# A change to a kernel

A Trainium2 kernel in raw Bass. Each change is traced through the code before it is run; then its result is given, and at the end why.

## The inputs

From the reference program:

~~~python
D_MODEL = 1024
BATCH = 1
SEQ = 128
DEPTH = 2
DEC_BATCH = 1
DEC_SEQ = 256
PAST_LEN = 128
GRID_W = 64
HEAD_DIM = 64
ATTN_HEADS = 8
ATTN_KV_HEADS = 2
ATTN_GROUP = ATTN_HEADS // ATTN_KV_HEADS
DIFF_HEADS = 4
DIFF_QK_DIM = 2 * HEAD_DIM
DIFF_V_DIM = 2 * HEAD_DIM
RWKV_HEADS = 8
RWKV_HEAD_DIM = 64
BRANCH_WIDTH = 512
W_LORA = 64
A_LORA = 64
G_LORA = 128
D_FF = 2816
Q_BLOCK = 128
N_BRANCH = 3
N_MOD = 9
ROPE_THETA = 10000.0
ROPE_AXIS_DIM = HEAD_DIM // 2
DEEPNORM_ALPHA = (2.0 * DEPTH) ** 0.25
DEEPNORM_BETA = (8.0 * DEPTH) ** -0.25
LN_EPS = 1e-5
RMS_EPS = 1e-6
RWKV_GN_EPS = 64e-5
A_Q_W = ATTN_HEADS * HEAD_DIM
A_KV_W = ATTN_KV_HEADS * HEAD_DIM
B_QK_W = DIFF_HEADS * DIFF_QK_DIM
B_V_W = DIFF_HEADS * DIFF_V_DIM
C_IN_W = 3 * BRANCH_WIDTH + 2 * W_LORA + 2 * A_LORA + G_LORA
IN_SPLITS = (N_BRANCH * D_MODEL, A_Q_W, A_KV_W, A_KV_W, B_QK_W, B_QK_W, B_V_W, C_IN_W)
IN_WIDTH = sum(IN_SPLITS)
kernel_name = 'hybrid_flow_prefix_trunk'
~~~

The reference program's inputs, by name, type and shape:

~~~text
x_prompt: float32 [1, 128, 1024]
x_sample: float32 [1, 256, 1024]
cache_attn_k: float32 [1, 2, 2, 128, 64]
cache_attn_v: float32 [1, 2, 2, 128, 64]
cache_diff_k: float32 [1, 2, 4, 128, 128]
cache_diff_v: float32 [1, 2, 4, 128, 128]
state_rwkv: float32 [1, 2, 2, 8, 64, 64]
c: float32 [1, 1024]
c_ctx: float32 [1024]
w_mod: float32 [2, 1024, 9216]
b_mod: float32 [2, 9216]
ln_g: float32 [2, 3, 1024]
ln_b: float32 [2, 3, 1024]
ffn_w_in: float32 [2, 2, 1024, 5632]
ffn_w_out: float32 [2, 2, 2816, 1024]
w_in: float32 [2, 1024, 7296]
qk_norm_g: float32 [2, 2, 64]
diff_lambda: float32 [2, 4, 64]
diff_subln_g: float32 [2, 128]
rwkv_mu: float32 [2, 1920]
rwkv_w0: float32 [2, 2, 512]
rwkv_w2: float32 [2, 2, 64, 512]
rwkv_a0: float32 [2, 2, 512]
rwkv_a2: float32 [2, 2, 64, 512]
rwkv_g2: float32 [2, 128, 512]
rwkv_k_k: float32 [2, 512]
rwkv_k_a: float32 [2, 512]
rwkv_r_k: float32 [2, 8, 64]
rwkv_gn_g: float32 [2, 512]
rwkv_gn_b: float32 [2, 512]
w_up: float32 [2, 3, 512, 1024]
w_out: float32 [2, 1024, 1024]
~~~

## The kernel

This version passes the check below. Parts that the changes do not touch are left out, as marked.

~~~python
import math
from contextlib import ExitStack
import numpy as np
import concourse.bass as bass
from concourse import mybir
ALU = mybir.AluOpType
ACT = mybir.ActivationFunctionType
AX_X = mybir.AxisListType.X
F32 = mybir.dt.float32
F32R = mybir.dt.float32r
D = 1024
KD = D // 128
# ... lines 13 to 33 left out
C_BLOCKS = 15
# ... lines 35 to 38 left out
NQ = TOK // CH
# ... lines 40 to 195 left out
    after = [first + -(-inner * (i + 1) // steps) for i in range(steps)]
# ... lines 197 to 199 left out
def build(nc, I, O):
# ... lines 201 to 211 left out
    with glob:
        def sb(name, shape, dt=F32, ctx=glob):
            return ctx.enter_context(nc.sbuf_tensor(name, shape, dt))
        def sem(name):
            sems.append(glob.enter_context(nc.semaphore(name)))
            return sems[-1]
# ... lines 218 to 251 left out
        eps, half = lam[:, 8:12], lam[:, 12:12 + 2 * NQ].rearrange("p (d q) -> p d q", d=2)
# ... lines 253 to 274 left out
        with ExitStack() as mix:
            cmix = sb("cmix", [128, C_BLOCKS, TOK], ctx=mix)
# ... lines 277 to 302 left out
            with ExitStack() as ph:
# ... lines 304 to 310 left out
                ar = sb("ar", [128, 2, 2, NQ, 2, CH], ctx=ph)
# ... lines 312 to 321 left out
                sg = sb("sg", [128, 2, TOK], ctx=ph)
                aa = sb("aa", [128, 2, TOK], ctx=ph)
                cs = sb("cs", [128, 2, TOK], ctx=ph)
                zi = sb("zi", [128, 2, TOK], ctx=ph)
                eh = sb("eh", [128, 2, 2, NQ], ctx=ph)
                gg = sb("gg", [128, 2, 2, NQ], ctx=ph)
                gnr = sb("gnr", [128, NCH, 2], ctx=ph)
                sp = sb("sp", [128, 4, CH], ctx=ph)
                spo = sb("spo", [128, 2, CH], ctx=ph)
                sld = sb("sld", [128, 2, NB, CH], ctx=ph)
                ksq = (guc[:, 0, :], guc[:, 1, :], tl[:, 0:NQ, :].rearrange("p q s -> p (q s)"),
                       tl[:, NQ:2 * NQ, :].rearrange("p q s -> p (q s)"))
                rn = ln_st[:, :].rearrange("p (c h) -> p c h", c=NCH)
        out_hi = xm_lo
        brc_hi, brc_lo = xm_hi[:, 0:NB, :], xm_hi[:, NB:2 * NB, :]
        grs, xts, btoks, ktoks = (gr2, gr), (xt2, xt), (btok2, btok), (ktok2, ktok)
        acc = [glob.enter_context(nc.psum_tensor(f"acc{i}", [128, 512], F32)) for i in range(ACC)]
        pb = [glob.enter_context(nc.psum_tensor(f"pb{i}", [128, 512], F32)) for i in range(4)]
        raw_in = [sem(f"raw_in{i}") for i in range(RAW)]
        hi_done, lo_done, chunk_used = sem("hi_done"), sem("lo_done"), sem("chunk_used")
        acc_free = [sem(f"acc_free{i}") for i in range(ACC)]
        mod_in = [sem(f"mod_in{i}") for i in range(MODR)]
        modx_in = [sem(f"modx_in{i}") for i in range(MODR)]
        mod_done = sem("mod_done")
        mod_row, mod_t = sem("mod_row"), sem("mod_t")
        dch, ach, pch = sem("dve_chain"), sem("act_chain"), sem("pool_chain")
        par_in, par_t, par_done = sem("par_in"), sem("par_t"), sem("par_done")
        xf_ready, xhi_ready, xm_ready, scaled = sem("xf_ready"), sem("xhi_ready"), sem("xm_ready"), sem("scaled")
        cond_ready, hhi_done, h_ready = sem("cond_ready"), sem("hhi_done"), sem("h_ready")
        d_ready, sq_ready, sq_used = (sem(n) for n in ("d_ready", "sq_ready", "sq_used"))
        tile_sum, tok_sums, stat_ready, spread_t = (sem(n) for n in ("tile_sum", "tok_sums", "stat_ready", "spread_t"))
        var_ready, std_done, n_ready, x_ready = (sem(n) for n in ("var_ready", "std_done", "n_ready", "x_ready"))
        lam_in, lam_b, lam_dot, lam_exp, lam_done = (sem(n) for n in ("lam_in", "lam_b", "lam_dot", "lam_exp", "lam_done"))
        pads, cin_ready, csum_ready, cmix_ready = (sem(n) for n in ("pads", "cin_ready", "csum_ready", "cmix_ready"))
        qsq_ready, qn_ready = sem("qsq_ready"), sem("qn_ready")
        rms_sums, rms_std, rms_inv, rms_spread = (sem(n) for n in ("rms_sums", "rms_std", "rms_inv", "rms_spread"))
        rot_done, rope_ready, swap_done, swap_ready = (sem(n) for n in ("rot_done", "rope_ready", "swap_done", "swap_ready"))
        cache_in, kt_done, kc_ready = (sem(n) for n in ("cache_in", "kt_done", "kc_ready"))
        vt_done, kout_t, kout_ready, kv_out = (sem(n) for n in ("vt_done", "kout_t", "kout_ready", "kv_out"))
        scored, max_done, exp_done, probs_ready = (sem(n) for n in ("scored", "max_done", "exp_done", "probs_ready"))
        probs_t, probs_t_ready, weighted_done = (sem(n) for n in ("probs_t", "probs_t_ready", "weighted_done"))
        tile_read, branch_hi, branch_ready = (sem(n) for n in ("tile_read", "branch_hi", "branch_ready"))
        sub_sq, sub_done = sem("sub_sq"), sem("sub_done")
        sig_done, gated, merged_done, merged_hi = (sem(n) for n in ("sig_done", "gated", "merged_done", "merged_hi"))
        lora_in, lora_act, vtok_t, vtok_ready = (sem(n) for n in ("lora_in", "lora_act", "vtok_t", "vtok_ready"))
        kk_sq, kk_ms, kk_std, rn_ready, rn_t, kk_ready = (
            sem(n) for n in ("kk_sq", "kk_ms", "kk_std", "rn_ready", "rn_t", "kk_ready"))
        lora_decay, decay_done, lora_rate, rate_done, sg_ready = (
            sem(n) for n in ("lora_decay", "decay_done", "lora_rate", "rate_done", "sg_ready"))
# ... lines 371 to 377 stand in the diff
        state_in, state_t, sp_ready = (sem(n) for n in ("state_in", "state_t", "sp_ready"))
        r_done, r_ready, sa_done, sas_ready = (sem(n) for n in ("r_done", "r_ready", "sa_done", "sas_ready"))
        sn_done, o_done, o_read = (sem(n) for n in ("sn_done", "o_done", "o_read"))
        spo_ready, spo_t, snew_ready, st_out = (sem(n) for n in ("spo_ready", "spo_t", "snew_ready", "st_out"))
        gn_mean, gn_moved, gn_taken, gn_var, gnr_ready, gnr_t, key_part = (
            sem(n) for n in ("gn_mean", "gn_moved", "gn_taken", "gn_var", "gnr_ready", "gnr_t", "key_part"))
        bonus_in, bonus_sum, bonus_read, out_gate, out_done = (
            sem(n) for n in ("bonus_in", "bonus_sum", "bonus_read", "out_gate", "out_done"))
        brc_hi_s, brc_ready = sem("brc_hi_done"), sem("brc_ready")
        init_in, x_in, init_t, init_done, y_t, y_done, y_rest, y_out = (
            sem(n) for n in ("init_in", "x_in", "init_t", "init_done", "y_t", "y_done", "y_rest", "y_out"))
        def linker(eng, chain):
            count = {}
            def done(ins, s):
                count[s.name] = count.get(s.name, 0) + 1
                ins.then_inc(s, 1)
                eng.wait_ge(s, count[s.name])
            def link(ins):
                done(ins, chain)
            def freed(ins, key):
                ins.then_inc(free_sem(key), 1)
                wait_freed(eng, key)
            return link, done, freed
        def early_bank(m):
            return pb[(m + 2) % 4]
        def lx_bank(n, d):
            return pb[d + 2 * (1 - n % 2)]
        def u_bank(n, d):
            return pb[d + 2 * (n % 2)]
        def gbank(key):
            if key == ("w", 0) or key == ("w", 1):
                return early_bank(key[1])
            return acc[group_no[key] % ACC]
        def wait_group(eng, key):
            eng.wait_ge(chunk_used, group_end[key] + 1)
        def free_sem(key):
            return acc_free[group_no[key] % ACC]
        def wait_freed(eng, key):
            eng.wait_ge(free_sem(key), group_no[key] // ACC + 1)
        in_layer = 2 * (NQUAD - PRE_Q)
        def cond_at(j, k):
            return condW[:, k, 30 - 2 * j:62 - 2 * j]
        def pre_slot(p):
            return modw[:, p % MODR, :, :] if p < MODR or p >= 2 * MODR else modx[:, p % MODR, :, :]
        def pre_sem(p):
            return mod_in[p % MODR] if p < MODR or p >= 2 * MODR else modx_in[p % MODR]
        def pre_count(p, inside):
            if MODR <= p < 2 * MODR:
                return 16
# ... lines 427 to 574 left out
        with nc.Fori(0, DEPTH, hint_back_edge=True) as l:
# ... lines 576 to 603 left out
            with nc.Block() as block:
# ... lines 605 to 705 left out
                def _(pe):
# ... lines 707 to 726 left out
                    def project(key, base=None, step=None, half=None, tile=xm_tile):
                        open_chunk(key)
                        open_group(key)
                        for k in range(KD):
# ... lines 731 to 734 left out
                            if half is not None and k == 4:
                                half()
# ... lines 737 to 836 left out
                    def up(br, mp, hi, lo, half=None):
                        key = ("u", br, mp)
                        open_chunk(key)
                        for e in range(2):
                            gk = ("u", br, 2 * mp + e)
                            open_group(gk)
                            if half is not None and e == 1:
                                half()
# ... lines 845 to 982 left out
                    def filler(key, half):
# ... lines 984 to 988 left out
                        elif key[0] == "u":
                            if key[2] == 0:
                                pe.wait_ge(branch_ready, NB)
                            up(*key[1:], br_hi, br_lo, half)
                        else:
                            project(key, half=half)
# ... lines 995 to 1001 left out
                        for key in fillers[u]:
                            if second is not None and key[0] not in ("rot", "vt"):
                                filler(key, lambda: turn(units[u - 1], 1))
                                second = None
                            else:
                                filler(key, None)
                        assert second is None
                        if u >= 2 and units[u - 2]["last"] and units[u - 2]["tile"] >= NB:
                            sub_spread_out(units[u - 2])
                        if u >= 1:
                            weigh(units[u - 1])
                    def quads(out, lhs, rhs, start, stop, cross=False):
                        for i, hp in enumerate(HALVES):
                            mm = pe.matmul(out[HALVES[1 - i] if cross else hp], lhs[hp], rhs[hp], start=start, stop=stop,
                                           skip_group_check=True)
                        return mm
                    def turn_vtok(j):
                        for q in range(NQ):
                            mm = quads(pb[j][:, q * CH:(q + 1) * CH], cmix[:, 8 + j, q * CH:(q + 1) * CH], id64, True, True)
                        mm.then_inc(vtok_t, 1)
                    def key_sums():
                        for j in range(NB):
                            pe.wait_ge(kk_sq, j + 1)
                            for c in range(NCH):
                                mm = pe.matmul(pb[2][:, 2 * NB * c + 2 * j:2 * NB * c + 2 * j + 2], ksq[j][:, c * 128:(c + 1) * 128],
                                               heads2, start=True, stop=True)
                        mm.then_inc(kk_ms, 1)
                    def prepare_norm(j):
                        pe.wait_ge(rn_ready, 1)
                        if j >= 1:
                            pe.wait_ge(rate_done, 2 * j + 1)
                        expand(acc[1] if j >= 1 else pb[3], rn, 2 * j).then_inc(rn_t, 1)
                    def prepare_decay(j, d):
                        if j == 0:
                            bank = pb[d]
                        else:
                            bank = (acc[3], pb[1])[d]
                            if d == 1 and j >= 2:
                                pe.wait_ge(xt_ready, 2 * (NL + 1) * (j - 1))
                            elif d == 0 and j >= 3:
                                pe.wait_ge(out_done, j - 2)
                        pe.matmul(bank[:, 0:TOK], lora_w[HALVES[d], j * 128:(j + 1) * 128], cmix[HALVES[d], 12, :],
                                  start=True, stop=True).then_inc(lora_decay, 1)
                    def prepare_rate(j, d):
                        if j == 0:
                            pe.wait_ge(decay_done, d + 1)
                        bank = pb[d] if j == 0 else acc[1 - d]
                        pe.matmul(bank[:, 0:TOK], lora_a[HALVES[d], j * 128:(j + 1) * 128], cmix[HALVES[d], 13, :],
                                  start=True, stop=True).then_inc(lora_rate, 1)
                    def gram(j, p):
# ... lines 1052 to 1057 stand in the diff
                            pe.wait_ge(decay_done, 2 * j + 4)
                        elif j == 0:
                            pe.wait_ge(vtok_ready, NB)
                        else:
                            pe.wait_ge(xt_ready, 2 * (NL + 1) * j - 3 + p)
                        for e in range(2):
                            q = (2 * p + e) % NQ
                            for i in range(2):
                                at = e * 4 * CH + i * 2 * CH
                                mm = quads(bank[:, at:at + 2 * CH], (bt, kt)[i][:, d, q * CH:(q + 1) * CH],
                                           ar[:, j % 2, d, q, :, :].rearrange("p a t -> p (a t)"), True, True)
                        mm.then_inc(gram_done, 1)
                    def turn_tok(j, d, i):
                        k = 2 * d + i
                        if k >= 1:
                            pe.wait_ge(tok_ready, 4 * j + k)
                        elif j + 1 < NB:
                            pe.wait_ge(decay_done, 2 * j + 3)
                        else:
                            pe.wait_ge(out_done, j - 1)
                        for q in range(NQ):
                            mm = quads(acc[3][:, q * CH:(q + 1) * CH], (bt, kt)[i][:, d, q * CH:(q + 1) * CH], id64, True, True)
                        mm.then_inc(tok_t, 1)
                    def turn_start(j, d):
                        pe.wait_ge(gram_read, 6 * j + 3 + 3 * d)
                        pe.wait_ge(xt0_ready, 2 * j + d + 1)
                        for q in range(NQ):
                            mm = quads(pb[d][:, q * CH:(q + 1) * CH], xts[j % 2][:, NQ * d + q, :], id64, True, True)
                            if d == 1:
                                mm = quads(pb[3][:, q * CH:(q + 1) * CH], id64, xts[j % 2][:, NQ + q, :], True, True, True)
                        mm.then_inc(xi_t, 1)
                    def lx_ready(j, n, d):
                        pe.wait_ge(ltm_ready, 2 * NL * j + 2 * (n - 1) + d + 1)
                        pe.wait_ge(xi_ready, 2 * NL * j + 2 * (n - 1) + d + 1)
                    def u_ready(j, n, d):
                        pe.wait_ge(tl_ready, 2 * NL * j + 2 * (n - 1) + d + 1)
                        pe.wait_ge(xt_ready, 2 * (NL + 1) * j + 2 * (n - 1) + d + 1)
                        if n == 1:
                            pe.wait_ge(gram_read, 6 * j + 5 + d)
                    def lx_quads(n, d, q):
                        return quads(lx_bank(n, d)[:, q * CH:(q + 1) * CH], ltm[:, NQ * d + q, :], xi[:, NQ * d + q, :],
                                     True, True, d == 1)
                    def u_quads(j, n, d, q):
                        return quads(u_bank(n, d)[:, q * CH:(q + 1) * CH], xts[j % 2][:, NQ * d + q, :], tl[:, NQ * d + q, :],
                                     True, True, d == 1)
                    def ut_quads(j, n, d, q):
                        out, cross = lx_bank(n, d)[:, q * CH:(q + 1) * CH], n == NL and d == 1
                        if cross:
                            quads(out, id64, xts[j % 2][:, NQ * d + q, :], True, False, True)
                        return quads(out, tl[:, NQ * d + q, :], xts[j % 2][:, NQ * d + q, :], not cross, True, cross)
# ... lines 1108 to 1144 left out
                    def scan_right(j, i):
# ... lines 1146 to 1150 left out
                        for s, d, q in held:
                            mm = quads(slot(acc[0], s), ar[:, j % 2, d, q, 0, :], sp[:, s, :], False, True)
# ... lines 1153 to 1166 left out
                        for s, d, q in held:
                            quads(slot(acc[2], q), sp[:, s, :], ar[:, j % 2, d, q, 1, :], False, False)
# ... lines 1169 to 1210 left out
                    def tile_gate(j):
                        pe.wait_ge(bonus_read, j + 1)
                        pe.matmul(acc[3][:, 0:TOK], lora_g[:, j * 128:(j + 1) * 128], cmix[:, 14, :], start=True, stop=True
# ... lines 1214 to 1358 left out
                def _(act):
# ... lines 1360 to 1470 left out
                    done(act.activation(cmix[:, 12, :], cmix[:, 12, :], ACT.Tanh), lora_act)
                    done(act.activation(cmix[:, 14, :], cmix[:, 14, :], ACT.Sigmoid), lora_act)
# ... lines 1473 to 1475 left out
                        if t >= 3:
                            act.wait_ge(weighted_done, turn_unit[t - 3] + 1)
                        done(act.activation(pT[:, t % 3, :, :].rearrange("p k t -> p (k t)")[:, 0:w], pb[2][:, 0:w], ACT.Copy
                                       ), probs_t_ready)
                    def exps(un):
                        w = 128 if un["c"] == 0 else TOK
                        for n, _ in un["sets"]:
                            act.wait_ge(max_done, n + 1)
                            if n >= 4:
                                act.wait_ge(probs_t, set_turn[n - 4] + 1)
                            done(act.activation(pr[:, n % 4, 0:w], pb[n % 2][:, 0:w], ACT.Exp, scale=SCALE,
                                           bias=st[:, n % 4, 1:2], accum_out=st[:, n % 4, 2:3]), exp_done)
                    def finish_a(un):
                        act.wait_ge(weighted_done, un["u"] + 1)
                        done(act.activation(br_hi[:, un["tile"], :], pb[3][:, 0:TOK], ACT.Copy), branch_hi)
                    def sub_square(un):
                        act.wait_ge(tile_read, un["tile"] - NB + 1)
                        done(act.activation(t1[:, :], t2[:, :], ACT.Square), sub_sq)
                    def sub_root(un):
                        act.wait_ge(rms_sums, 5 + un["tile"] - NB + 1)
                        done(act.activation(rsub[:, :], pb[3][:, 0:NCH], ACT.Sqrt, scale=1.0 / 128, bias=eps[:, 1:2]), rms_std)
                    def sub_high(un):
                        k = un["tile"] - NB
                        if k == 0:
                            act.wait_ge(chunk_used, chunk_no[("u", 0, KD // 2 - 1)] + 1)
                        act.wait_ge(sub_done, k + 1)
                        done(act.activation(br_hi[:, k, :], t2[:, :], ACT.Copy), branch_hi)
                    for u, un in enumerate(units):
                        if u >= 1:
                            copy_turned(units[u - 1])
                        exps(un)
                        sub = u >= 2 and units[u - 2]["last"] and units[u - 2]["tile"] >= NB
                        if sub:
                            sub_root(units[u - 2])
                        for key in fillers[u]:
                            if key[0] not in ("rot", "vt"):
                                ahead(key)
                        if 1 <= u <= NB * NCH:
                            copy_turned(units[u - 1], 1)
                        for key in fillers[u]:
                            if key[0] == "g":
                                take(key)
                        if sub:
                            sub_high(units[u - 2])
                        if u >= 1 and units[u - 1]["last"]:
                            (finish_a if un["tile"] <= NB and units[u - 1]["tile"] < NB else sub_square)(units[u - 1])
                    copy_turned(units[-1])
                    def prepare_decay(g):
                        j, d = g // 2, g % 2
# ... lines 1525 to 1530 stand in the diff
                    def prepare_rate(g):
                        j, d = g // 2, g % 2
                        act.wait_ge(lora_rate, g + 1)
                        if g >= 2:
                            act.wait_ge(ab_ready, g - 1)
                        bank = acc[1 - d] if j >= 1 else pb[d]
                        done(act.activation(aa[:, d, :], bank[:, 0:TOK], ACT.Tanh, scale=0.5,
                                            bias=half_bias[:, 8 + 4 * d + j:9 + 4 * d + j]), rate_done)
                    def key_factor(g):
                        j, d = g // 2, g % 2
                        done(act.activation(kt[:, d, :], aa[:, d, :], ACT.Identity, scale=small[:, 12 + j:13 + j],
                                            bias=small[:, 8 + j:9 + j]), key_part)
                    def prepare_square(j):
                        done(act.activation(ksq[j], cmix[:, 4 + j, :], ACT.Square, scale=par[:, 151 + j:152 + j]), kk_sq)
                    def prepare_roots():
                        act.wait_ge(kk_ms, 1)
                        done(act.activation(rn[:, :, :].rearrange("p c h -> p (c h)"), pb[2][:, 0:2 * NB * NCH], ACT.Sqrt,
                                            bias=eps[:, 3:4]), kk_std)
                    def take_vtok(j):
                        act.wait_ge(vtok_t, j + 1)
                        done(act.activation(vtok[:, j, :, :].rearrange("p q v -> p (q v)"), pb[j][:, 0:TOK], ACT.Copy), vtok_ready)
                    def exp_reads(g):
                        d = g % 2
                        act.wait_ge(z_ready, g + 1)
                        link(act.activation((cs, sg)[d][:, d, :], zi[:, d, :], ACT.Exp, scale=-KAPPA))
                    def exp_writes(g):
                        d = g % 2
                        mine = (sg, cs)[d][:, d, :]
                        link(act.activation(mine, mine, ACT.Exp, scale=-KAPPA))
                    def exp_keys(g):
                        d = g % 2
                        link(act.activation(zi[:, d, :], zi[:, d, :], ACT.Exp, scale=KAPPA))
                    def exp_halves(g):
                        j, d = g // 2, g % 2
                        done(act.activation(eh[:, j % 2, d, :], half[:, d, :], ACT.Exp, scale=-KAPPA), exps_done)
                    def gram(j, p):
                        n, bank = 6 * j + p, pb[(p + 2) % 4]
                        if j >= 1 and p == 0:
                            act.wait_ge(ltm_ready, 2 * NL * j)
                        act.wait_ge(gram_done, n + 1)
                        done(act.activation(lt[:, 2 * p:2 * p + 2, :],
                                            bank[:, :].rearrange("p (u c) -> p u c", u=2)[:, :, 0:CH], ACT.Copy), lt_ready)
                    def copy_tok(j, d, i):
                        act.wait_ge(tok_t, 4 * j + 2 * d + i + 1)
                        done(act.activation((btoks, ktoks)[i][j % 2][:, NQ * d:NQ * d + NQ, :].rearrange("p q k -> p (q k)"),
                                            acc[3][:, 0:TOK], ACT.Copy), tok_ready)
                    def level_lx(j, n, d):
                        act.wait_ge(tl_done, 2 * NL * j + 2 * (n - 1) + d + 1)
                        done(act.activation(tl[:, NQ * d:NQ * d + NQ, :].rearrange("p q s -> p (q s)"), lx_bank(n, d)[:, 0:TOK], ACT.Copy
                                       ), tl_ready)
# ... lines 1581 to 1744 left out
                def _(pool):
# ... lines 1746 to 1772 left out
                        pool.wait_ge(tok_sums, 2 * s + 1)
                        pool.wait_ge(sq_ready, KD * s + 2)
                        done(add(sqs, sq[:, 0, :], sq[:, 1, :]), sq_used)
                        for m in (2, 3):
                            pool.wait_ge(sq_ready, KD * s + m + 1)
                            done(add(sqs, sqs, sq[:, m, :]), sq_used)
                        wait_freed(pool, keyf(5))
                        link(add(xs, x[:, 4, :], x[:, 5, :]))
                        for m in (4, 5):
                            pool.wait_ge(sq_ready, KD * s + m + 1)
                            link(add(sqs, sqs, sq[:, m - 4, :]))
                        wait_freed(pool, keyf(6))
                        link(add(xs, xs, x[:, 6, :]))
                        pool.wait_ge(sq_ready, KD * s + 7)
                        done(add(sqs, sqs, sq[:, 2, :]), tile_sum)
                    scale_x()
                    norm_adds(0, lambda m: ("o", 0, m))
                    low(1)
                    done(pool.memset(cin[:, :, :], 0.0), pads)
                    for i in range(C_BLOCKS):
                        wait_freed(pool, ("c", i))
                        if i >= 2:
                            pool.wait_ge(cmix_ready, i - 1)
                        done(pool.tensor_tensor(csum[:, i % 2, :], cin[:, i % 3, 0:386], cin[:, i % 3, 2:388], ALU.add
                                           ), csum_ready)
                    affine_x(0)
                    def mask(j, n, d):
                        if n == 1:
                            pool.wait_ge(lt_ready, 6 * j + 3 * d + 3)
                        at = 2 * NL * j + 2 * (n - 1) + d
                        if at >= 2:
                            pool.wait_ge(tl_done, at - 1)
                        o = CO_LEV + (2 * n + d) * CH
                        u = slice(NQ * d, NQ * d + NQ)
                        done(pool.tensor_tensor(ltm[:, u, :], lt[:, u, :], over(cst[:, o:o + CH], NQ), ALU.mult), ltm_ready)
                    def decay(g):
                        pool.wait_ge(decay_done, g + 1)
                        done(pool.tensor_scalar(sg[:, g % 2, :], sg[:, g % 2, :], 0.5, 0.5, ALU.mult, ALU.add), sg_ready)
                    def rate(g):
                        d = g % 2
                        pool.wait_ge(key_part, g + 1)
                        link(pool.tensor_scalar(aa[:, d, :], aa[:, d, :], 0.5, 0.5, ALU.mult, ALU.add))
                    def keys(g):
                        j, d = g // 2, g % 2
                        pool.wait_ge(key_raw, g + 1)
                        pool.wait_ge(kk_ready, j + 1)
                        if d == 0:
                            if j >= 2:
                                pool.wait_ge(bonus_in, j - 1)
                            link(pool.tensor_scalar(ksum[:, j % 2, :], kt[:, 0, :], 1.0, 0.0, ALU.mult, ALU.add))
# ... lines 1823 to 1828 stand in the diff
                                           ), brc_ready)
                    for g in range(2):
                        decay(g)
                    for g in range(2):
                        rate(g)
                        keys(g)
                    for j in range(NB):
                        nxt, old = j + 1 < NB, j >= 1
                        if nxt:
                            decay(2 * j + 2)
                            decay(2 * j + 3)
                        for n in range(1, NL + 1):
                            mask(j, n, 0)
                            mask(j, n, 1)
                            if n == 3 and nxt:
                                rate(2 * j + 2)
                                rate(2 * j + 3)
                            if n == 4 and nxt:
# ... lines 1847 to 1852 stand in the diff
                    norm_adds(1, lambda m: ("w", m))
                    low(3)
                    affine_x(1)
                    norm_adds(2, lambda m: ("o", 1, m))
                @block.vector
                def _(dve):
                    link, done, freed = linker(dve, dch)
                    nsplit = [PRE]
                    def splits_to(n):
                        for c in range(nsplit[0], min(n + 1, NCHUNK)):
                            dve.wait_ge(hi_done, c + 1 - PRE)
                            w = chunk_len(chunk_list[c])
                            done(dve.tensor_tensor(w_lo[:, c % SPL, 0:w], raw[:, c % RAW, 0:w],
                                              w_hi[:, c % SPL, 0:w].bitcast(F32), ALU.subtract), lo_done)
                            nsplit[0] = c + 1
                    def ahead(key):
                        splits_to(chunk_no[key] + LOOK)
                    def low_tile(base, m):
                        dve.wait_ge(xhi_ready, KD * base + m + 1)
                        dve.tensor_tensor(xm_lo[:, m, :], sq[:, m % 4, :], xm_hi[:, m, :].bitcast(F32), ALU.subtract
                                          ).then_inc(xm_ready, 1)
                    def low():
                        for m in range(KD):
                            low_tile(0, m)
                    def residual(s, key, m):
                        wait_group(dve, key)
                        dve.wait_ge(scaled, s + 1)
                        for gi, (a, b) in enumerate(GROUPS):
                            ins = dve.scalar_tensor_tensor(out=x[:, m, a:b], in0=gbank(key)[:, a:b],
                                                           scalar=modv[:, 3 * s + 2, m, gi:gi + 1], in1=x[:, m, a:b],
                                                           op0=ALU.mult, op1=ALU.add)
                        freed(ins, key)
                    def shift_tile(s, m):
                        ins = dve.tensor_tensor(x[:, m, :], x[:, m, :], gbank(("shift", s))[:, 0:TOK], ALU.add)
                        if m <= NSH:
                            done(ins, d_ready)
                        elif m == KD - 1:
                            freed(ins, ("shift", s))
                        else:
                            link(ins)
                    def norm_residual(s, key, m):
                        if m == KD - 1 and s < 2:
                            splits_to(group_end[key] + LOOK + 1)
                        if m == NSH:
                            dve.wait_ge(tok_sums, 2 * s + 1)
                            done(dve.tensor_scalar(shift_c, pb[3][:, 0:NCH], -1.0 / (128 * NSH), None, ALU.mult), stat_ready)
                        if m == NSH + 1:
                            for i in range(NSH + 1):
                                shift_tile(s, i)
# ... lines 1902 to 1961 left out
                    for i in range(C_BLOCKS):
# ... lines 1963 to 1967 left out
                        link(dve.scalar_tensor_tensor(out=cmix[:, i, 0:TP], in0=csum[:, i % 2, 0:TP], scalar=mu,
                                                 in1=cin[:, i % 3, 1:1 + TP], op0=ALU.mult, op1=ALU.add))
                        done(dve.scalar_tensor_tensor(out=cmix[:, i, TP:TOK], in0=csum[:, i % 2, TP + 2:TOK + 2], scalar=mu,
# ... lines 1971 to 2098 left out
                            if key[0] == "bv":
                                take_values(key[1] + 1)
                            elif key[0] == "vt":
                                take_turned(key[1])
                            elif key[0] == "rot":
                                rope(key[1], gbank(key))
                            elif key[0] == "u":
                                for e in range(2):
                                    gate_up(0, 2 * key[2] + e, None, None)
                        if sub:
                            sub_scale(units[u - 2])
                            sub_low(units[u - 2])
                        if u >= 1 and units[u - 1]["last"]:
                            (finish_a if units[u - 1]["tile"] < NB else sub_read)(units[u - 1])
                    def gate_pair(mp):
                        if mp < 2:
                            ahead(("u", 1, mp))
                        for e in range(2):
                            gate_up(1, 2 * mp + e, gate1, gu[:, e, :] if mp < 3 else (osum[:, :], ksum[:, 1, :])[e])
                    def key_roots():
                        dve.wait_ge(kk_std, 1)
                        done(dve.reciprocal(rn[:, :, :], rn[:, :, :]), rn_ready)
                    def chunked(t):
                        return t.rearrange("p (q t) -> p q t", q=NQ)
                    def prepare_norm(j):
                        dve.wait_ge(rn_t, j + 1)
                        done(dve.scalar_tensor_tensor(out=kk[:, :], in0=cmix[:, 4 + j, :], scalar=par[:, 151 + j:152 + j],
                                                      in1=(acc[1] if j >= 1 else pb[3])[:, 0:TOK], op0=ALU.mult, op1=ALU.mult
                                                      ), kk_ready)
                    def sum_decays(g):
                        d = g % 2
                        dve.wait_ge(sg_ready, g + 1)
                        link(dve.tensor_tensor_scan(cs[:, d, :], cst[:, CO_RST:CO_RST + TOK], sg[:, d, :], 0.0, ALU.mult, ALU.add))
                    def centre_sums(g):
                        d = g % 2
                        link(dve.tensor_scalar(half[:, d, :], chunked(cs[:, d, :])[:, :, CH - 1], 0.5, None, ALU.mult))
                        mid = half[:, d, :].rearrange("p (q o) -> p q o", o=1).to_broadcast([128, NQ, CH])
                        if d == 0:
                            link(dve.tensor_tensor(chunked(zi[:, d, :]), chunked(cs[:, d, :]), mid, ALU.subtract))
                            done(dve.tensor_tensor(sg[:, d, :], zi[:, d, :], sg[:, d, :], ALU.subtract), z_ready)
                        else:
                            link(dve.tensor_tensor(chunked(cs[:, d, :]), mid, chunked(cs[:, d, :]), ALU.subtract))
                            done(dve.tensor_tensor(zi[:, d, :], cs[:, d, :], sg[:, d, :], ALU.add), z_ready)
                    def prepare_keys(g):
                        j, d = g // 2, g % 2
                        dve.wait_ge(key_part, g + 1)
                        done(dve.tensor_tensor(kt[:, d, :], kt[:, d, :], cmix[:, 4 + j, :], ALU.mult), key_raw)
                    def prepare_queries(g, half=None):
                        j, d = g // 2, g % 2
# ... lines 2148 to 2154 stand in the diff
                        dve.wait_ge(exps_done, g + 1)
                        link(dve.tensor_tensor(gg[:, j % 2, d, 0:NQ - 1], eh[:, j % 2, d, 0:NQ - 1], eh[:, j % 2, d, 1:NQ], ALU.mult))
                        link(dve.scalar_tensor_tensor(out=ar[:, j % 2, d, :, 0, :], in0=chunked(kk[:, :]), scalar=-1.0,
                                                      in1=chunked(writes[:, d, :]), op0=ALU.mult, op1=ALU.mult))
                    def prepare_decayed(g):
                        d = g % 2
                        dve.wait_ge(key_ready, g + 1)
                        link(dve.tensor_tensor(bt[:, d, :], aa[:, d, :], zi[:, d, :], ALU.mult))
                        done(dve.tensor_tensor(kt[:, d, :], kt[:, d, :], zi[:, d, :], ALU.mult), ab_ready)
                    def gram(j, p):
                        d, n, bank = p // 3, 6 * j + p, pb[(p + 2) % 4]
                        dve.wait_ge(lt_ready, n + 1)
                        src = bank[:, :].rearrange("p (u c) -> p u c", u=2)[:, :, CH:4 * CH]
                        o = CO_MASK + 3 * CH * d
                        done(dve.tensor_tensor(grs[j % 2][:, 2 * p:2 * p + 2, :, :].rearrange("p u a t -> p u (a t)"), src,
                                               over(cst[:, o:o + 3 * CH], 2), ALU.mult), gram_read)
                    def first_level(j, d):
                        o = CO_LEV + d * CH
                        u = slice(NQ * d, NQ * d + NQ)
                        dve.wait_ge(lt_ready, 6 * j + 3 * d + 3)
                        done(dve.tensor_tensor(xts[j % 2][:, u, :], lt[:, u, :], over(cst[:, o:o + CH], NQ), ALU.mult), xt0_ready)
                    def first_level_done(j, d):
                        u = slice(NQ * d, NQ * d + NQ)
                        dve.wait_ge(xi_t, 2 * j + d + 1)
                        done(dve.tensor_tensor(xi[:, u, :], pb[d][:, 0:TOK].rearrange("p (q s) -> p q s", q=NQ),
                                               over(id64, NQ), ALU.add), xi_ready)
                        src = xts[j % 2][:, u, :] if d == 0 else pb[3][:, 0:TOK].rearrange("p (q s) -> p q s", q=NQ)
                        done(dve.tensor_tensor(xts[j % 2][:, u, :], src, over(id64, NQ), ALU.add), xt_ready)
                    def add_u(j, n, d):
                        mine = xi[:, NQ * d:NQ * d + NQ, :].rearrange("p q s -> p (q s)")
                        dve.wait_ge(u_done, 2 * (NL - 1) * j + 2 * (n - 1) + d + 1)
                        done(dve.tensor_tensor(mine, mine, u_bank(n, d)[:, 0:TOK], ALU.add), xi_ready)
                    def add_ut(j, n, d):
                        u = slice(NQ * d, NQ * d + NQ)
                        dve.wait_ge(ut_done, 2 * NL * j + 2 * (n - 1) + d + 1)
                        mine = xts[j % 2][:, u, :].rearrange("p q s -> p (q s)")
                        if n == NL and d == 1:
                            done(dve.tensor_copy(mine, lx_bank(n, d)[:, 0:TOK]), xt_ready)
                        else:
                            done(dve.tensor_tensor(mine, mine, lx_bank(n, d)[:, 0:TOK], ALU.add), xt_ready)
                    def scaled_states(out, new, by):
                        return dve.tensor_tensor(out, new.rearrange("p (s v) -> p s v", s=2),
                                                 by.rearrange("p (s o) -> p s o", o=1).to_broadcast([128, 2, CH]), ALU.mult)
                    def chain_factors(t, j, at):
                        flat = t[:, j % 2, :, :].rearrange("p d q -> p (d q)")
                        return flat[:, at[0]:NQ + at[1] + 1:NQ + at[1] - at[0]]
                    def scan_start(j):
                        dve.wait_ge(state_t, j + 1)
                        done(scaled_states(sp[:, 0:2, :], acc[1][:, 0:2 * CH], chain_factors(eh, j, (2, NQ - 1))), sp_ready)
# ... lines 2204 to 2214 left out
                    def tile_bonus(j):
                        done(dve.scalar_tensor_tensor(out=guc[:, 0, :], in0=cmix[:, j, :], scalar=par[:, 159 + j:160 + j],
# ... lines 2217 to 2221 left out
                    def tile_share(j):
                        dve.wait_ge(bonus_sum, j + 1)
                        done(dve.tensor_tensor(guc[:, 0, :], cmix[:, 8 + j, :], acc[3][:, 0:TOK], ALU.mult), bonus_read)
# ... lines 2225 to 2398 left out
    arrays, I, O = {}, {}, {}
# ... lines 2400 to 2402 left out
        I[name] = nc.dram_tensor(f"in_{name}", a.shape, _mybir.dt.from_np(a.dtype), kind="ExternalInput").ap()
# ... lines 2404 to 2411 left out
~~~

## The check

Each version is built for the chip and then run in the instruction-level simulator with its race detector on. The run must end, and the outputs must be finite and agree with the reference within bounds. A version can fail by a data race, a semaphore race, a deadlock, NaN or inf, wrong values, a read of memory that it has not written, or a refusal by the build. The simulator fills memory that was never written with NaN and refuses most reads of bytes that still belong to an earlier tile.

## Change 1, to the kernel above

~~~diff
--- before.py
+++ after.py
@@ -371,7 +371,7 @@
         z_ready, exps_done, key_raw, key_ready, ab_ready = (
             sem(n) for n in ("z_ready", "exps_done", "key_raw", "key_ready", "ab_ready"))
         tok_t, tok_ready, gram_done, gram_read = (sem(n) for n in ("tok_t", "tok_ready", "gram_done", "gram_read"))
-        lt_ready = sem("lt_ready")
+        lt_ready, query_ready = sem("lt_ready"), sem("query_ready")
         ltm_ready, xt0_ready, xt_ready, xi_t, xi_ready = (
             sem(n) for n in ("ltm_ready", "xt0_ready", "xt_ready", "xi_t", "xi_ready"))
         tl_done, tl_ready, u_done, ut_done = (sem(n) for n in ("tl_done", "tl_ready", "u_done", "ut_done"))
@@ -1052,6 +1052,8 @@
                         d, n, bank = p // 3, 6 * j + p, pb[(p + 2) % 4]
                         if p % 3 == 0:
                             pe.wait_ge(ab_ready, 2 * j + d + 1)
+                            if j >= 1:
+                                pe.wait_ge(query_ready, 2 * (j - 1) + d + 1)
                         if p >= 4:
                             pe.wait_ge(gram_read, n - 3)
                         elif p == 3 and j + 1 < NB:
@@ -1525,6 +1527,8 @@
                         act.wait_ge(lora_decay, g + 1)
                         if g >= 2:
                             act.wait_ge(ab_ready, g - 1)
+                        if g >= 4:
+                            act.wait_ge(query_ready, g - 3)
                         bank = (acc[3], pb[1])[d] if j >= 1 else pb[d]
                         done(act.activation(sg[:, d, :], bank[:, 0:TOK], ACT.Tanh, scale=0.5, bias=half_bias[:, 4 * d + j:4 * d + j + 1]
                                        ), decay_done)
@@ -1823,6 +1827,12 @@
                         else:
                             link(pool.tensor_tensor(ksum[:, j % 2, :], ksum[:, j % 2, :], kt[:, 1, :], ALU.add))
                         done(pool.tensor_tensor(aa[:, d, :], aa[:, d, :], kk[:, :], ALU.mult), key_ready)
+                    def queries(g):
+                        j, d = g // 2, g % 2
+                        reads = (cs, sg)[d]
+                        pool.wait_ge(exps_done, g + 1)
+                        done(pool.tensor_tensor(ar[:, j % 2, d, :, 1, :], cmix[:, j, :].rearrange("p (q t) -> p q t", q=NQ),
+                                                reads[:, d, :].rearrange("p (q t) -> p q t", q=NQ), ALU.mult), query_ready)
                     def tile_low(j):
                         pool.wait_ge(brc_hi_s, j + 1)
                         done(pool.tensor_tensor(brc_lo[:, j, :], osum[:, :], brc_hi[:, j, :].bitcast(F32), ALU.subtract
@@ -1847,6 +1857,8 @@
                                 keys(2 * j + 2)
                         if nxt:
                             keys(2 * j + 3)
+                            queries(2 * j + 2)
+                            queries(2 * j + 3)
                         if old:
                             tile_low(j - 1)
                     tile_low(NB - 1)
@@ -2148,7 +2160,7 @@
                         reads, writes = ((cs, sg), (sg, cs))[d]
                         if half != 1:
                             scaled_keys(g, j, d, writes)
-                        if half != 0:
+                        if half != 0 and j == 0:
                             link(dve.tensor_tensor(ar[:, j % 2, d, :, 1, :], cmix[:, j, :].rearrange("p (q t) -> p q t", q=NQ),
                                                    chunked(reads[:, d, :]), ALU.mult))
                     def scaled_keys(g, j, d, writes):
~~~

### Trace

1. The diff, hunk by hunk.
 - Semaphores: `query_ready` is added through `sem()`.
 - PE `gram(j, p)`: at p = 0 and p = 3, for j >= 1, a wait on `query_ready` for `2 * (j - 1) + d + 1`.
 - ACT `prepare_decay(g)`: for g >= 4, a wait on `query_ready` for `g - 3`, ahead of the write of `sg[:, d, :]`.
 - Pool: new `queries(g)`, reading `cmix[:, j, :]` and `(cs, sg)[d][:, d, :]`, writing `ar[:, j % 2, d, :, 1, :]`.
 - Pool loop: `queries(2 * j + 2)` and `queries(2 * j + 3)` after `keys(2 * j + 3)`, under `nxt`.
 - DVE `prepare_queries`: the same multiply now only for j == 0.

2. Counts. `queries` runs for g = 2, 3 (iteration 0), 4, 5 (iteration 1), 6, 7 (iteration 2), since NB = 4. Query g leaves the count at g - 1. `gram(1, 0)` waits 1, which is query 2; `gram(1, 3)` waits 2, query 3; `gram(2, 0)` waits 3, query 4; `gram(3, 3)` waits 6, query 7. Each is the query of g = 2j + d. ACT at g = 4 waits 1 (query 2), at g = 7 waits 4 (query 5): always query g - 2. Only Pool increments, and `done` waits on each increment, so a count names one instruction. `sem()` appends the new semaphore to `sems` with the others, so it is in whatever handling that list gets per layer.

3. Legality. All three operands are in SBUF, fp32, with 128 partitions and three matching dims of NQ by CH. The Trainium skill's GPSIMD page bars PSUM operands, and none is PSUM here. In `queries`, `reads` and `NQ` are bound, and the inline rearrange replaces the DVE-only helper `chunked`. This closes.

4. Are the multiplicands written before Pool reads them? `pool.wait_ge(exps_done, g + 1)` meets `exp_halves(g)`. `exp_reads(g)` writes `cs[:, 0, :]` for d = 0 and `sg[:, 1, :]` for d = 1, ending in `link`, an ACT wait on its own completion. The printed order of the definitions is reads, writes, keys, halves; the call site is left out, but the replaced DVE multiply rested on the same `exps_done` count in `scaled_keys`. `cmix[:, 0..3]` come from DVE, and Pool already waited for `cmix_ready` 13 at i = 14 (`i - 1`), so tiles 0 to 12 are complete. This closes.

5. Can `sg[:, 1, :]` be overwritten under the Pool read? The next writer is ACT `prepare_decay(g + 2)`. For query 3 that is g = 5, which waits `query_ready` 2, exactly query 3; for query 5 it is g = 7, waiting 4. Queries 0 and 1 stay on DVE, and g = 2, 3 keep the old `ab_ready` wait. Pool `decay` also writes `sg`, but after `decay_done` and on Pool after the query's own wait.

6. Can `cs[:, 0, :]` be overwritten? Its next writer is DVE `sum_decays(g + 2)`, which waits `sg_ready` for g + 3. That increment comes from Pool `decay(g + 2)` at the top of the following iteration, after `queries(g)` completed. With g = 2: `decay(4)` in iteration 1 follows `queries(2)` at the end of iteration 0. No extra wait is needed.

7. Readers of the new product. PE `gram` reads `ar[:, j % 2, d, q, :, :]` at p = 0 to 2 for d = 0 and p = 3 to 5 for d = 1. The wait at `p % 3 == 0` covers the two followers on the same queue. The scan reads `ar[..., 1, :]` of the same tile after its gram. DVE writes only index 0 of that dim for j >= 1, so the two writers touch disjoint bytes.

8. Is the old content of the slot still being read? Tile j + 1 writes slot (j + 1) % 2 in Pool iteration j, the slot of tile j - 1. `tile_low(j - 1)` at the end of that iteration shows that tile j - 1's output is finished around iteration j, so its scan shares the iteration. In iteration 0 there is no older tile, so queries 2 and 3 overwrite nothing pending in this layer's tiles. In iteration 1, query 4 overwrites tile 0's queries, which `quads(slot(acc[2], q), sp[:, s, :], ar[:, j % 2, d, q, 1, :], ...)` reads. `queries` has no direct wait on that scan.

9. What indirect order exists? Before query 4, Pool has passed `mask(1, NL, 1)`, whose wait is `tl_done` for `at - 1` = 2·NL + 2(NL - 1), that is level NL - 1, d = 1, of tile 1. TensorE matmuls complete in program order by the Trainium skill's TensorE page, so every scan matmul issued on PE before that level is finished. Pool has also passed `key_raw` 6 from DVE and waits for `exps_done` 5, an ACT event behind DVE `z_ready`. The PE interleaving of scan steps and levels is left out, so the order cannot be fully proved.

10. Evidence on that placement. `prepare_decay(j + 2, 0)` on PE waits `out_done` for j, i.e. tile j - 1's output, and `gram(j + 1, 3)` waits for the decays of j + 2 through `decay_done`. So tile j - 1 must clear its scan, group-norm transfers and gate near the start of the next round. That favours scan reads ending before the last levels, and the queries stand after the last mask. The suspicion stays open, but no printed line shows a violation.

11. Deadlock. `gram(j + 1, 0)` now needs `queries(2j + 2)`, behind `keys(2j + 3)` and `mask(j, NL, 1)`. The mask needs only `tl_done` of level NL - 1, and this gram already waits `xt_ready` for all but three counts of tile j, reaching level NL - 1, d = 0. Likewise ACT `gram(j + 1, 0)` already waits for every mask through `ltm_ready`. `keys(2j + 3)` needs `key_raw` from DVE `prepare_keys(2j + 3)`, whose `key_part` was already required by Pool `rate(2j + 3)` at n == 3. If DVE placed that call after its own `gram(j + 1, 0)` there would be a cycle; its place is left out, and nothing printed puts it there. At p = 3, `queries(2j + 3)` needs `exps_done`, which the keys behind `ab_ready` also use.

12. ACT `prepare_decay(4)` waits query 2, which Pool issues in iteration 0 from ACT exponentials of g = 2, earlier work. `tile_low(j - 1)` now stands behind the queries, whose inputs are tile j + 1's preparation and not tile j - 1's output. No cycle shows.

13. Weighing. Counts, reads of `cs` and `sg`, gram's read and legality close. The riskiest new access is Pool's write of `ar[:, j % 2, d, :, 1, :]` against the scan of tile j - 2; the line that orders it, as far as printed, is `pool.wait_ge(tl_done, at - 1)` in the last mask together with PE order. The forecast is a pass, with a race on that slot as the main remaining risk and a cycle through `keys` second.

Verdict before the run: it passes the check (chance of passing: 72 in 100).

### Result

The version passed the check. It also gave the right result on a Trainium2 chip.

## Why change 1 passed

A near version failed with a data race:

~~~text
RaceCondition: Single-core race (core 0)
WRITE(sg) without proper synchronization with prior op READ(sg) which is Pool instruction #76, but this WRITE is only synchronized with Pool instructions through #75.
Prior Instruction I-14365 :  PL TensorTensor wait:S[exps_done]>=4 out=[dt.float32@ar_set+2368:[[3072, 128], [128, 6], [1, 64]]] in=[dt.float32@cmix_set+384:[[5760, 128], [1, 384]], dt.float32@sg_set+384:[[768, 128], [1, 384]]] op=AluOpType.mult  update:S[query_ready]++1
[cut]
~~~

From that version to this one:

~~~diff
--- before.py
+++ after.py
@@ -1528,4 +1528,6 @@
                         if g >= 2:
                             act.wait_ge(ab_ready, g - 1)
+                        if g >= 4:
+                            act.wait_ge(query_ready, g - 3)
                         bank = (acc[3], pb[1])[d] if j >= 1 else pb[d]
                         done(act.activation(sg[:, d, :], bank[:, 0:TOK], ACT.Tanh, scale=0.5, bias=half_bias[:, 4 * d + j:4 * d + j + 1]
~~~

The edit is easiest to break at `sg[:, 1, :]`. `queries` for d = 1 reads it on Pool, and ACT `prepare_decay` rewrites it two groups later. The older wait, `act.wait_ge(ab_ready, g - 1)`, was enough while DVE did the multiply. It does not cover the Pool read: `ab_ready` follows `key_ready` from `keys(2 * j + 3)`, and both query calls come after that.

The passing version adds `act.wait_ge(query_ready, g - 3)`. For g = 5 it waits for 2, which is query 3; for g = 7 it waits for 4, which is query 5.

The near version lacks this wait. Its message gives the Pool read as `S[exps_done]>=4`, so g = 3. The output offset 2368 = 1536 + 768 + 64 is slot 1, d = 1, query index 1, and the `sg` offset 384 is d = 1. The write is not named; it is likely `prepare_decay(5)`. That write was ordered only through Pool #75, one short of the read at #76.

The deciding rule comes from code and message: a reader moved to another engine must itself be covered by what the writer waits for, for example its own count or a later one of its engine, before the buffer is rewritten. `cs[:, 0, :]` needs no new wait, because `sum_decays` waits for `sg_ready` from the next iteration's `decay`, which follows `queries` on Pool.

The trace in hindsight. The forecast was right. Step 5 decided it: g = 5 waits for 2 and g = 7 for 4, which is the very wait the near version lacks. Step 6 closed the other source buffer. Step 13 ranked the `ar` slot as the riskiest access, while the run that failed was on `sg`.

Step 4 rested on a call site left out; steps 8 to 10 rested on the unprinted interleaving of scan and levels, and step 10 was partly a guess about timing. Step 11 rested on DVE call order left out. The pass settles for the simulator that no race on the `ar` slot and no cycle was met; the lines that order that slot are still not printed. The chip run gave the right result.

To carry over. When a multiply moves from one engine to another, find the next writer of each source it reads, and check that the writer's wait covers the new reader's completion, for example by its own count or a later one of its engine, and not just the old engine's read.
